# A change to a kernel

A Trainium2 kernel in Tile for eight cores. Each change is traced through the code before it is run; then its result is given, and at the end why.

## The inputs

From the reference program:

~~~python
D_MODEL = 1024
BATCH = 1
SEQ = 256
DEPTH = 2
CHUNK = 64
Q_BLOCK = 128
N_A_LAYERS = DEPTH // 2
N_B_LAYERS = DEPTH - N_A_LAYERS
DIFF_HEAD_DIM = 64
DIFF_V_DIM = 2 * DIFF_HEAD_DIM
DIFF_HEADS = D_MODEL // DIFF_V_DIM
DIFF_WIDTH = DIFF_HEADS * DIFF_V_DIM
MLA_NOPE_DIM = 128
MLA_ROPE_DIM = 64
MLA_V_DIM = 128
MLA_HEADS = D_MODEL // MLA_V_DIM
MLA_Q_RANK = 384
MLA_KV_RANK = 256
ROPE_BASE = 10000.0
N_EXPERTS = 32
N_GROUPS = 8
TOP_K = 2
EXPERT_FF = 256
NORM_EPS = 1e-5
DEEPNORM_ALPHA = (2 * DEPTH) ** 0.25
DEEPNORM_BETA = (8 * DEPTH) ** -0.25
kernel_name = 'hybrid_diffattn_mla_moe_deepnorm'
_drawn_inputs = setup_float32
def setup_float32(seed: int = 0) -> dict:
    key = jax.random.key(0)
    ks = jax.random.split(key, 19)
    d = D_MODEL
    def nrm(k, shape, scale):
        return jax.random.normal(k, shape, dtype=jnp.float32) * scale
    return {
        'x': nrm(ks[0], (BATCH, SEQ, d), 1.0),
        'diff_w_qkv': nrm(ks[1], (N_A_LAYERS, d, 3 * DIFF_WIDTH), d ** -0.5),
        'diff_lambda': nrm(ks[2], (N_A_LAYERS, 4, DIFF_HEAD_DIM), 0.1),
        'diff_subln_g': 1.0 + nrm(ks[3], (N_A_LAYERS, DIFF_V_DIM), 0.01),
        'diff_w_o': nrm(ks[4], (N_A_LAYERS, DIFF_WIDTH, d), DEEPNORM_BETA * DIFF_WIDTH ** -0.5),
        'mla_w_kv_a': nrm(ks[5], (d, MLA_KV_RANK + MLA_ROPE_DIM), d ** -0.5),
        'mla_kv_norm_g': 1.0 + nrm(ks[6], (MLA_KV_RANK,), 0.01),
        'mla_w_kv_b': nrm(ks[7], (MLA_KV_RANK, MLA_HEADS * (MLA_NOPE_DIM + MLA_V_DIM)), MLA_KV_RANK ** -0.5),
        'mla_w_q_a': nrm(ks[8], (N_B_LAYERS, d, MLA_Q_RANK), d ** -0.5),
        'mla_q_norm_g': 1.0 + nrm(ks[9], (N_B_LAYERS, MLA_Q_RANK), 0.01),
        'mla_w_q_b': nrm(ks[10], (N_B_LAYERS, MLA_Q_RANK, MLA_HEADS * (MLA_NOPE_DIM + MLA_ROPE_DIM)), MLA_Q_RANK ** -0.5),
        'mla_w_o': nrm(ks[11], (N_B_LAYERS, MLA_HEADS * MLA_V_DIM, d), DEEPNORM_BETA * (MLA_HEADS * MLA_V_DIM) ** -0.5),
        'router_w': nrm(ks[12], (d, N_EXPERTS), d ** -0.5),
        'router_b': nrm(ks[13], (N_EXPERTS,), 0.01),
        'moe_w_gate': nrm(ks[14], (DEPTH, N_EXPERTS, d, EXPERT_FF), d ** -0.5),
        'moe_w_up': nrm(ks[15], (DEPTH, N_EXPERTS, d, EXPERT_FF), d ** -0.5),
        'moe_w_down': nrm(ks[16], (DEPTH, N_EXPERTS, EXPERT_FF, d), DEEPNORM_BETA * EXPERT_FF ** -0.5),
        'ln_g': 1.0 + nrm(ks[17], (DEPTH, 2, d), 0.01),
        'ln_b': nrm(ks[18], (DEPTH, 2, d), 0.01),
    }
def setup_float32(seed=0):
    import zlib
    import numpy as np
    out = dict(_drawn_inputs(seed))
    spreads = {}
    factors = {'diff_subln_g': 8.0, 'mla_kv_norm_g': 8.0, 'mla_q_norm_g': 8.0}
    for name, (base, spread) in spreads.items():
        noise = np.random.default_rng([zlib.crc32(name.encode()), seed]).standard_normal(out[name].shape)
        drawn = base * np.exp(spread * noise) if base else spread * noise
        out[name] = jnp.asarray(drawn.astype(out[name].dtype))
    for name, factor in factors.items():
        out[name] = (out[name] * factor).astype(out[name].dtype)
    return out
def setup_inputs():
    return {k: jnp.asarray(v).astype(jnp.bfloat16) for k, v in setup_float32(0).items()}
~~~

## The kernel

This version passes the check below. Parts that the changes do not touch are left out, as marked.

~~~python
import math
import numpy as np
import ml_dtypes
import concourse.bass as bass
from concourse import mybir
F32 = mybir.dt.float32
BF = mybir.dt.bfloat16
F16 = mybir.dt.float16
U32 = mybir.dt.uint32
ACT = mybir.ActivationFunctionType
ALU = mybir.AluOpType
AX = mybir.AxisListType
EPS = 1e-5
ALPHA = 4.0 ** 0.25
LAM0 = 0.8 - 0.6 * math.exp(0.0)
QSCALE = 192.0 ** -0.5
GROUPS = [list(range(8))]
CAP = 64
MB = 4
def input_shard_spec():
    c = ("core_a", "core_b", "hbm")
    return {
        "mla_w_kv_b": (None, c),
        "mla_w_q_b": (None, None, c),
        "moe_w_gate": (None, c, None, None),
        "moe_w_up": (None, c, None, None),
        "moe_w_down": (None, c, None, None),
    }
def _bias_table():
    q = np.arange(128)
    out = np.zeros((9, 128, 384), np.float32)
# ... lines 32 to 40 left out
    return out.astype(ml_dtypes.bfloat16)
def _rope_np():
    inv = 10000.0 ** (-np.arange(0, 64, 2, dtype=np.float64) / 64)
    ang = np.arange(256, dtype=np.float64)[None, :] * inv[:, None]
    c, s = np.cos(ang), np.sin(ang)
    return np.concatenate([c, c, -s, s], axis=0).astype(np.float32)
def kernel(tc, ins, outs):
# ... lines 48 to 61 left out
    ):
        def psB(shape=(128, 512), dtype=F32):
            return pp.tile(list(shape), dtype, name="psb", tag="B", bufs=7)
        def after(a, b, sync=True):
            kind = mybir.DependencyClass.Sync if sync else mybir.DependencyClass.NoSync
            why = mybir.DependencyReason.DATA if sync else mybir.DependencyReason.SCHED_ONLY
            tc.add_manual_dep(a.ins, b.ins.name, mybir.DependencyInfo(kind, why))
        def warm(n, dep, src=None):
            src = on512[:] if src is None else src
            w = pp.tile([128, 512], F32, name="warm", tag="W", bufs=1)
            f = src.shape[-1]
            for i in range(n):
                m = nc.tensor.matmul(w[:, 0:f], onesh[:], src, start=True, stop=True, skip_group_check=True)
                if i == 0 and dep is not None:
                    after(m, dep, dep.ins.engine != m.ins.engine)
        chain = []
        stream = []
        def issue(n=None, gate=None, window=4):
            for a in [stream.pop(0) for _ in range(len(stream) if n is None else n)]:
                d = nc.sync.dma_start(out=a[0], in_=a[1])
                if gate is not None:
                    after(d, gate)
                if len(a) == 2:
                    if len(chain) >= window:
                        after(d, chain[-window])
                    chain.append(d)
        onesh = wp.tile([128, 128], F16, name="onesh")
        nc.vector.memset(onesh[:], 1.0)
        onesb = wp.tile([128, 128], BF, name="onesb")
        nc.vector.memset(onesb[:], 1.0)
        ones1 = wp.tile([128, 128], F32, name="ones1")
        nc.vector.memset(ones1[:], 1.0)
        def eye(t, ones):
            nc.gpsimd.affine_select(
                out=t[:], in_=ones[:], pattern=[[1, 128]], compare_op=ALU.is_equal, fill=0.0, base=0, channel_multiplier=-1
            )
        idb = wp.tile([128, 128], BF, name="idb")
        eye(idb, onesb)
        xs = ap.tile([128, 2, 1024], BF, name="xs")
# ... lines 101 to 103 left out
        wqkv = [wp.tile([128, 8, 128], BF, name=f"wqkv{j}") for j in range(3)]
        wsrc = ins["diff_w_qkv"][0].rearrange("(k p) f -> p k f", p=128)
        def load_qkv(j, c):
            nc.sync.dma_start(out=wqkv[j][:, c], in_=wsrc[:, c, bass.ds(pid_sp * 128 + j * 1024, 128)])
        load_qkv(0, slice(0, 8))
        load_qkv(1, slice(0, 4))
        load_qkv(1, slice(4, 8))
        bias0 = wp.tile([128, 384], BF, name="bias0")
        nc.sync.dma_start(out=bias0[:], in_=biasd[bass.ds(pid_sp, 1)].rearrange("o p f -> p (o f)"))
        lamt = wp.tile([128, 2, 2, 64], BF, name="lamt")
# ... lines 114 to 118 left out
        prow = wp.tile([96, 128], BF, name="prow")
        nc.vector.memset(prow[:], 0.0)
        lnr = wp.tile([32, 256], BF, name="lnr")
        wo = wp.tile([128, 8, 1024], BF, name="wo0", tag="wo")
        wosrc = ins["diff_w_o"][0].rearrange("(h p) d -> p h d", p=128)
        rwb = wp.tile([128, 8, 32], BF, name="rwb")
        rb = wp.tile([32, 32], BF, name="rb")
        xq = ap.tile([128, 256], BF, name="xq")
        wqa = wp.tile([128, 8, 384], BF, name="wqa")
        wkva = wp.tile([128, 8, 320], BF, name="wkva")
        csh = wp.tile([128, 32], F32, name="csh")
        c2 = wp.tile([128, 384], F32, name="c2")
        bias1 = wp.tile([128, 384], BF, name="bias1")
        wqb = wp.tile([128, 3, 192], BF, name="wqb")
        wkvb = wp.tile([128, 2, 256], BF, name="wkvb")
        moes = []
        def moe_stream(l):
            ws = [
                (
                    wp.tile([128, 8, 256], BF, name=f"wg{l}{e}", tag="wg", bufs=MB),
                    wp.tile([128, 8, 256], BF, name=f"wu{l}{e}", tag="wu", bufs=MB),
                    wp.tile([128, 2, 1024], BF, name=f"wd{l}{e}", tag="wd", bufs=MB),
                )
                for e in range(4)
            ]
            for e in range(4):
                for i, n in enumerate(("moe_w_gate", "moe_w_up")):
                    src = ins[n][l, e].rearrange("(c p) f -> p c f", p=128)
                    for j in (slice(0, 4), slice(4, 8)):
                        stream.append((ws[e][i][:, j], src[:, j]))
            for e in range(4):
                src = ins["moe_w_down"][l, e].rearrange("(j p) d -> p j d", p=128)
                for j in range(2):
                    stream.append((ws[e][2][:, j], src[:, j]))
            moes.append(ws)
        small = [
            (prow[64:65, :], ins["diff_subln_g"][:, :]),
            (prow[0:32, :], ins["ln_g"].rearrange("l i (c p) -> (l i c) p", p=128)),
            (prow[32:64, :], ins["ln_b"].rearrange("l i (c p) -> (l i c) p", p=128)),
            (prow[65:68, :], ins["mla_q_norm_g"][0].rearrange("(c p) -> c p", p=128)),
            (prow[68:70, :], ins["mla_kv_norm_g"].rearrange("(c p) -> c p", p=128)),
# ... lines 160 to 163 left out
        ]
        small += [(xq[32 * q : 32 * q + 32, :], ins["x"][0][bass.ds(pid_sp * 32, 32), q * 256 : q * 256 + 256]) for q in range(4)]
        for h in range(8):
            stream.append((wo[:, h], wosrc[:, h]))
            stream += [a + (0,) for a in small[2 * h : 2 * h + 2]]
        n_wo = len(stream)
        moe_stream(0)
        for w, n in ((wqa, ins["mla_w_q_a"][0]), (wkva, ins["mla_w_kv_a"])):
            src = n.rearrange("(c p) f -> p c f", p=128)
            for j in (slice(0, 4), slice(4, 8)):
                stream.append((w[:, j], src[:, j]))
        stream += [
            (csh[:], cshd[bass.ds(pid_sp, 1)].rearrange("o p f -> p (o f)")),
            (wkvb[:], ins["mla_w_kv_b"].rearrange("(c p) f -> p c f", p=128)),
# ... lines 178 to 182 left out
        idf = wp.tile([128, 128], F32, name="idf")
        eye(idf, ones1)
        idh = wp.tile([128, 128], F16, name="idh")
        nc.gpsimd.tensor_copy(out=idh[:], in_=idb[:])
        esh = wp.tile([128, 2, 32], F16, name="esh")
        nc.vector.memset(esh[:], 0.0)
        blkf = wp.tile([128, 128], F32, name="blkf")
        pick = wp.tile([32, 8, 4, 32], BF, name="pick")
        pm1 = wp.tile([128, 2], F32, name="pm1")
        nc.vector.memset(pm1[:, 0:1], 1.0)
        nc.vector.memset(pm1[:, 1:2], -1.0)
        eps3 = wp.tile([128, 3], F32, name="eps3")
# ... lines 195 to 197 left out
        mhalf = wp.tile([128, 1], F32, name="mhalf")
        nc.vector.memset(mhalf[:], -0.5)
        nc.scalar.preload_act_table_set("exp_and_others")
        iota2 = wp.tile([128, 2 * CAP], F32, name="iota2")
        nc.gpsimd.iota(iota2[:], [[0, 2], [1, CAP]], base=0, channel_multiplier=0, allow_small_or_imprecise_dtypes=True)
        tri = wp.tile([128, 128], F16, name="tri")
# ... lines 204 to 206 left out
        nc.gpsimd.memset(pick[:], 1.0)
        nc.gpsimd.affine_select(
            out=pick[:], in_=pick[:], pattern=[[-4, 8], [-1, 4], [0, 32]], compare_op=ALU.is_equal, fill=0.0, base=0, channel_multiplier=1
        )
        on512 = wp.tile([128, 512], F16, name="on512")
        nc.gpsimd.memset(on512[:], 1.0)
        warm(24, None, onesh[:])
        i32 = wp.tile([32, 4, 32], BF, name="i32")
        nc.vector.tensor_copy(out=i32[:], in_=idb[0:32, 0:32].unsqueeze(1).to_broadcast([32, 4, 32]))
        i16 = wp.tile([16, 8, 16], BF, name="i16")
        nc.vector.tensor_copy(out=i16[:], in_=idb[0:16, 0:16].unsqueeze(1).to_broadcast([16, 8, 16]))
        bps = psB((128, 144))
        i32f = i32[:].rearrange("k q t -> k (q t)")
        i16f = i16[:].rearrange("k q t -> k (q t)")
        nc.tensor.matmul(bps[:, 0:128], i32f, i32f, start=True, stop=True)
        nc.tensor.matmul(bps[:, 128:144], i16f, i16[:, 0, :], start=True, stop=True)
        nc.scalar.mul(out=blkf[:], in_=bps[:, 0:128], mul=1.0 / 1024)
        for h in range(2):
            nc.scalar.copy(out=esh[:, h, 16 * h : 16 * h + 16], in_=bps[:, 128:144])
        xT = ap.tile([128, 8, 256], BF, name="xT")
# ... lines 227 to 234 left out
        S = [psB((128, 256)) for _ in range(4)]
        KR = [(0, 128), (128, 384)]
        qps = psB((128, 256))
        kps = psB((128, 256))
        for j, ps in ((0, qps), (1, kps)):
            for c in range(8):
                nc.tensor.matmul(ps[:], wqkv[j][:, c, :], xT[:, c, :], start=(c == 0), stop=(c == 7))
        for t, (a, b) in enumerate(KR):
            for cp in range(2):
                nc.tensor.matmul(S[2 * t + cp][:, 0 : b - a], idb[:], bias0[:, a:b], start=True, stop=False, skip_group_check=True)
        qT = ap.tile([128, 256], F32, name="qT")
        kT = ap.tile([128, 256], F32, name="kT")
        nc.scalar.mul(out=qT[:], in_=qps[:], mul=0.125)
        nc.vector.tensor_copy(out=kT[:], in_=kps[:])
        for t, (a, b) in enumerate(KR):
            for cp in range(2):
                r = slice(cp * 64, cp * 64 + 64)
                nc.tensor.matmul(
                    S[2 * t + cp][:, 0 : b - a], qT[r, t * 128 : (t + 1) * 128], kT[r, 0 : b - a], start=False, stop=True, skip_group_check=True
                )
        vp = psB((128, 2, 128))
# ... lines 256 to 260 left out
        v0 = ap.tile([128, 2, 128], F32, name="v0")
        def bct(a, n=8):
            return a.unsqueeze(1).to_broadcast([128, n, 32])
        def bcc(a, n=8):
            return a.unsqueeze(2).to_broadcast([128, n, 32])
        def exchange(dst, src, **kw):
            with tc.collective(replica_groups=GROUPS, shared_outs=[dst], sems=1) as cc:
                (recv,) = cc.sems
                inc = cc.remote_dma_broadcast_einops(dst, src, remote_sem=recv, **kw)
                cc.wait_inc(recv, inc, acquire=[dst])
        ln_sq, ln_mm = [], []
        def ln_stats(st):
            mv = psB((128, 3))
            ln_mm[:] = [nc.tensor.matmul(mv[:], blkf[:], st[:], start=True, stop=True)]
            mvs = kp.tile([128, 3], F32, name="mvs")
            nc.vector.tensor_tensor(out=mvs[:], in0=mv[:], in1=eps3[:], op=ALU.add)
            var = kp.tile([128, 1], F32, name="var")
            nc.vector.scalar_tensor_tensor(
                out=var[:], in0=mvs[:, 0:1], scalar=mvs[:, 1:2], in1=mvs[:, 2:3], op0=ALU.mult, op1=ALU.add
            )
            rstd = kp.tile([128, 1], F32, name="rstd")
            nc.gpsimd.tensor_tensor(out=rstd[:], in0=var[:], in1=mhalf[:], op=ALU.pow)
            return mvs, rstd
        def ln_z(x, ps, alpha_in1=None):
            st = kp.tile([128, 3], F32, name="st")
            z = kp.tile([128, 256], F32, name="z")
            nc.vector.scalar_tensor_tensor(
                out=z[:], in0=x[:], scalar=ALPHA, in1=ps[:], op0=ALU.mult, op1=ALU.add, accum_out=st[:, 0:1]
            )
            nc.gpsimd.tensor_scalar(out=st[:, 1:2], in0=st[:, 0:1], scalar1=-1.0, scalar2=None, op0=ALU.mult)
            junk = kp.tile([128, 256], F32, name="junk")
            ln_sq[:] = [nc.scalar.activation(out=junk[:], in_=z[:], func=ACT.Square, accum_out=st[:, 2:3])]
            return z, st
        def ln_attn(x, ps, l, x1, x1h):
            z, st = ln_z(x, ps)
            zTp = psB((128, 8, 32))
            for j in range(2):
                nc.tensor.transpose(zTp[:, 4 * j : 4 * j + 4, :].rearrange("p q t -> p (q t)"), z[:, j * 128 : (j + 1) * 128], idf[:])
            zT = kp.tile([128, 8, 32], F32, name="zT")
            nc.vector.tensor_copy(out=zT[:], in_=zTp[:])
            mvs, rstd = ln_stats(st)
            L = psB((32, 32))
            for i in range(8):
                nc.tensor.matmul(L[:], zT[:, i, :], grw[l][:, 2 * (i % 4) + i // 4, :], start=(i == 0), stop=(i == 7))
            zg = kp.tile([128, 256], F32, name="zg")
            nc.vector.scalar_tensor_tensor(
                out=zg[:], in0=z[:], scalar=mvs[:, 1:2], in1=gbt[:, 0, 2 * l], op0=ALU.add, op1=ALU.mult
            )
            lg1 = kp.tile([32, 32], F32, name="lg1")
            nc.vector.scalar_tensor_tensor(
                out=lg1[:], in0=grow[l][:], scalar=mvs[0:32, 1:2], in1=L[:], op0=ALU.mult, op1=ALU.add
            )
            lg2 = kp.tile([32, 32], F32, name="lg2")
            nc.vector.scalar_tensor_tensor(
                out=lg2[:], in0=lg1[:], scalar=rstd[0:32, 0:1], in1=brow[l][:], op0=ALU.mult, op1=ALU.add
            )
            x1h_i = nc.vector.scalar_tensor_tensor(
                out=x1h[:], in0=zg[:], scalar=rstd[:, 0:1], in1=gbt[:, 1, 2 * l], op0=ALU.mult, op1=ALU.add
            )
            zs = kp.tile([128, 256], F32, name="zs")
            nc.gpsimd.tensor_scalar(out=zs[:], in0=zg[:], scalar1=rstd[:, 0:1], scalar2=None, op0=ALU.mult)
            nc.gpsimd.tensor_tensor(out=x1[:], in0=zs[:], in1=gbt[:, 1, 2 * l], op=ALU.add)
            ln_sq.append(x1h_i)
            return lg2
        def ln_moe(x1, f, l, dst):
            z, st = ln_z(x1, f)
            mvs, rstd = ln_stats(st)
            zg = kp.tile([128, 256], F32, name="zg")
            nc.vector.scalar_tensor_tensor(
                out=zg[:], in0=z[:], scalar=mvs[:, 1:2], in1=gbt[:, 0, 2 * l + 1], op0=ALU.add, op1=ALU.mult
            )
            nc.vector.scalar_tensor_tensor(
                out=dst[:], in0=zg[:], scalar=rstd[:, 0:1], in1=gbt[:, 1, 2 * l + 1], op0=ALU.mult, op1=ALU.add
            )
        def out_proj(zq, w, lhs):
            first = None
            for n, (h, o) in enumerate(lhs):
                for q in range(4):
                    m = nc.tensor.matmul(
                        zq[32 * q : 32 * q + 32, :], o, w[:, h, q * 256 : q * 256 + 256],
                        start=(n == 0), stop=(n == len(lhs) - 1), skip_group_check=True,
                    )
                    first = first or m
            return first
        def moe(l, lgt, x1h, weights):
            xg = kp.tile([128, 8, 256], F16, name="xg")
            rr = kp.tile([128, 2, 8], F16, name="rr")
            rs = kp.tile([32, 8, 8], F16, name="rs")
            th = kp.tile([32, 8, 4], F32, name="rth")
            nc.scalar.activation(out=th[:].rearrange("p g e -> p (g e)"), in_=lgt[:], func=ACT.Tanh, scale=0.5)
            sel = kp.tile([32, 8, 4], F32, name="sel")
            nc.vector.scalar_tensor_tensor(out=sel[:], in0=th[:], scalar=0.5, in1=rbh[:], op0=ALU.mult, op1=ALU.add)
            hi = kp.tile([32, 8, 2], F32, name="rhi")
            pr = kp.tile([32, 8, 2], F32, name="rpr")
            lo = kp.tile([32, 8, 2], F32, name="rlo")
# ... lines 356 to 358 left out
            t1 = kp.tile([32, 8], F32, name="t1")
            nc.vector.tensor_tensor(out=t1[:], in0=hi[:, :, 0], in1=hi[:, :, 1], op=ALU.add)
            t2 = kp.tile([32, 8], F32, name="t2")
            nc.vector.tensor_tensor(out=t2[:], in0=pr[:, :, 0], in1=pr[:, :, 1], op=ALU.max)
            t3 = kp.tile([32, 8], F32, name="t3")
            nc.vector.tensor_tensor(out=t3[:], in0=hi[:, :, 0], in1=hi[:, :, 1], op=ALU.min)
            t4 = kp.tile([32, 8], F32, name="t4")
            nc.vector.tensor_tensor(out=t4[:], in0=lo[:, :, 0], in1=lo[:, :, 1], op=ALU.max)
            gs = kp.tile([32, 8], F32, name="gs")
            nc.vector.tensor_tensor(out=gs[:], in0=t1[:], in1=t2[:], op=ALU.max)
            sec = kp.tile([32, 8], F32, name="sec")
            nc.vector.tensor_tensor(out=sec[:], in0=t3[:], in1=t4[:], op=ALU.max)
            gm = kp.tile([32, 1], F32, name="gm")
            nc.vector.tensor_reduce(out=gm[:], in_=gs[:], axis=AX.X, op=ALU.max)
            sig = kp.tile([32, 8, 4], F32, name="sig")
            nc.vector.tensor_scalar(out=sig[:], in0=th[:], scalar1=0.5, scalar2=0.5, op0=ALU.mult, op1=ALU.add)
            pk = kp.tile([32, 8, 4], F32, name="pk")
            nc.vector.tensor_tensor(
                out=pk[:], in0=sel[:], in1=sec[:].unsqueeze(2).to_broadcast([32, 8, 4]), op=ALU.is_ge
            )
            ws = kp.tile([32, 8, 4], F32, name="ws")
            nc.vector.tensor_tensor(out=ws[:], in0=pk[:], in1=sig[:], op=ALU.mult)
            cu = kp.tile([32, 8, 4], F32, name="cu")
            ssum = kp.tile([32, 1], F32, name="ssum")
            nc.vector.scalar_tensor_tensor(
                out=cu[:],
                in0=gs[:].unsqueeze(2).to_broadcast([32, 8, 4]),
                scalar=gm[:, 0:1],
                in1=ws[:],
                op0=ALU.is_ge,
                op1=ALU.mult,
                accum_out=ssum[:],
            )
            nc.vector.tensor_scalar(out=rs[:, :, 4], in0=gs[:], scalar1=gm[:, 0:1], scalar2=None, op0=ALU.is_ge)
            rinv = kp.tile([32, 1], F32, name="rinv")
            nc.vector.reciprocal(out=rinv[:], in_=ssum[:])
            nc.gpsimd.memset(rs[:, :, 5:8], 0.0)
            g_rs = nc.vector.tensor_scalar(
                out=rs[:, :, 0:4], in0=cu[:], scalar1=rinv[:, 0:1], scalar2=0.5, op0=ALU.mult, op1=ALU.mult
            )
            with tc.collective(replica_groups=GROUPS, shared_outs=[xg[:], rr[:]], sems=2) as cc:
                sx, sr = cc.sems
                ix = cc.remote_dma_broadcast_einops(xg[:], x1h[:], remote_sem=sx, repeat="R (g t) f -> S (R t) g f", sizes={"g": 8})
                ir = cc.remote_dma_broadcast_einops(rr[:], rs[:], remote_sem=sr, rearrange="R (h t) S f -> S (R t) h f", sizes={"h": 2})
                cc.wait_inc(sr, ir, acquire=[rr[:]])
                cc.wait_inc(sx, ix, acquire=[xg[:]])
            warm(8, ln_sq[1])
            pos = psB((128, 4))
            g_rr = nc.tensor.matmul(pos[:, 0:2], tri[:], rr[:, :, 4], start=True, stop=False, skip_group_check=True)
            nc.tensor.matmul(pos[:, 1:2], onesh[:], rr[:, 0, 4:5], start=False, stop=True, skip_group_check=True)
            nc.tensor.matmul(pos[:, 2:3], onesh[:], rr[:, 0, 4:5], start=True, stop=False, skip_group_check=True)
            nc.tensor.matmul(pos[:, 2:3], onesh[:], rr[:, 1, 4:5], start=False, stop=True, skip_group_check=True)
            off = kp.tile([128, 2], F32, name="off")
            nc.vector.tensor_scalar(out=off[:], in0=rr[:, :, 4], scalar1=-1024.0, scalar2=1024.0, op0=ALU.mult, op1=ALU.add)
            ps_ = kp.tile([128, 2], F32, name="ps_")
            nc.vector.tensor_tensor(out=ps_[:], in0=off[:], in1=pos[:, 0:2], op=ALU.add)
            cnt = kp.tile([1, 1], mybir.dt.int32, name="cnt")
            fs = kp.tile([128, 2, 2, 512], F16, name="fs")
            def one_pass(k):
                if k:
                    nc.vector.tensor_scalar(out=ps_[:], in0=ps_[:], scalar1=float(-CAP), scalar2=None, op0=ALU.add)
                pm = kp.tile([128, 2, 2 * CAP], F16, name="pm")
                for h in range(2):
                    nc.vector.tensor_scalar(out=pm[:, h], in0=iota2[:], scalar1=ps_[:, h : h + 1], scalar2=None, op0=ALU.is_equal)
                xc = kp.tile([128, 8, CAP], F16, name="xc")
                for half in range(2):
# ... lines 425 to 439 left out
                hs = kp.tile([128, 4, 2, CAP], F16, name="hs")
                for e in range(4):
# ... lines 442 to 450 left out
                    tt = kp.tile([128, 2, CAP], F32, name="tt", bufs=2)
                    nc.scalar.activation(out=tt[:], in_=gp[:], func=ACT.Tanh, scale=0.5)
                    if e == 0:
# ... lines 454 to 463 left out
                        wbs = kp.tile([128, 4, CAP], F32, name="wbs")
# ... lines 465 to 468 left out
                        pt = kp.tile([128, 2, 128], F16, name="pt")
                        nc.scalar.copy(out=pt[:], in_=pmt[:])
                    sl = kp.tile([128, 2, CAP], F32, name="sl", bufs=2)
                    nc.vector.scalar_tensor_tensor(
                        out=sl[:], in0=tt[:], scalar=1.0, in1=gp[:], op0=ALU.add, op1=ALU.mult
                    )
                    sw = kp.tile([128, 2, CAP], F32, name="sw", bufs=2)
                    nc.vector.tensor_tensor(
                        out=sw[:], in0=sl[:], in1=wbs[:, e].unsqueeze(1).to_broadcast([128, 2, CAP]), op=ALU.mult
                    )
                    hs0 = nc.vector.tensor_tensor(out=hs[:, e], in0=sw[:], in1=up[:], op=ALU.mult)
                    if e == 0 and k == 0:
                        after(nc.vector.tensor_copy(out=cnt[:], in_=pos[0:1, 2:3]), hs0, False)
                ys = kp.tile([128, 512], F16, name="ys")
                yps = [psB((128, 256)) for _ in range(2)]
                for es_ in ((0,), (1,), (2,), (3,)):
                    for a in range(2):
                        for e in es_:
                            for j in range(2):
                                for n in range(2):
                                    nc.tensor.matmul(
                                        yps[a][n * CAP : (n + 1) * CAP, :],
                                        hs[:, e, j],
                                        weights[e][2][:, j, n * 512 + a * 256 : n * 512 + a * 256 + 256],
                                        start=(e == 0 and j == 0),
                                        stop=(e == 3 and j == 1),
                                        skip_group_check=True,
                                    )
                nc.vector.tensor_copy(out=ys[:, 0:256], in_=yps[0][:])
                nc.scalar.copy(out=ys[:, 256:512], in_=yps[1][:])
                for a in range(2):
                    fp = [psB((128, 2, 256)) for _ in range(2)]
                    for h in range(2):
                        for n in range(2):
                            nc.tensor.matmul(
                                fp[n][:, h],
                                pt[n * CAP : (n + 1) * CAP, h, :],
                                ys[n * CAP : (n + 1) * CAP, a * 256 : a * 256 + 256],
                                start=True,
                                stop=True,
                            )
                    for n in range(2):
                        dst = fs[:, :, n, a * 256 : a * 256 + 256]
                        if k:
                            nc.vector.tensor_tensor(out=dst, in0=dst, in1=fp[n][:], op=ALU.add)
                        elif n == 0:
                            nc.vector.tensor_copy(out=dst, in_=fp[n][:])
                        else:
                            last_fs.append(nc.scalar.copy(out=dst, in_=fp[n][:]))
            last_fs = []
            one_pass(0)
            nreg = nc.values_load(cnt[0:1, 0:1], min_val=0, max_val=256)
            with tc.If(nreg > CAP):
                with tc.For_i(1, 256 // CAP, 1):
                    one_pass(1)
            fr = kp.tile([128, 2, 1024], F16, name="fr")
            exchange(fr[:], fs[:].rearrange("p h n f -> p h (n f)"), rearrange="R (S t) h f -> S (R t) h f")
            fsum = psB((128, 256))
            for h in range(2):
                for q in range(4):
                    nc.tensor.matmul(
                        fsum[32 * q : 32 * q + 32, :], esh[:, h], fr[:, h, q * 256 : q * 256 + 256], start=(h == 0), stop=(h == 1), skip_group_check=True
                    )
            return fsum
        lprod = ap.tile([128, 2, 64], F32, name="lprod")
        nc.gpsimd.tensor_tensor(out=lprod[:], in0=lamt[:, :, 0, :], in1=lamt[:, :, 1, :], op=ALU.mult)
        lsum = ap.tile([128, 2], F32, name="lsum")
        nc.vector.tensor_reduce(out=lsum[:], in_=lprod[:], axis=AX.X, op=ALU.add)
        lexp = ap.tile([128, 2], F32, name="lexp")
        nc.scalar.activation(out=lexp[:], in_=lsum[:], func=ACT.Exp)
        neglam = ap.tile([128, 1], F32, name="neglam")
        nc.vector.tensor_scalar(
            out=neglam[:], in0=lexp[:, 1:2], scalar1=lexp[:, 0:1], scalar2=-LAM0, op0=ALU.subtract, op1=ALU.add
        )
        nm = ap.tile([128, 4], F32, name="nm")
        sm = ap.tile([128, 4], F32, name="sm")
        P = ap.tile([128, 2, 384], F32, name="P")
        am = ap.tile([128, 384], F32, name="am")
        rt = ap.tile([128, 2], F32, name="rt")
        epsS = ap.tile([128, 2], F32, name="epsS")
        aT = ap.tile([128, 384], F32, name="aT")
# ... lines 550 to 556 left out
        nc.scalar.copy(out=v0[:], in_=vp[:])
# ... lines 558 to 572 left out
        par = wp.tile([128, 96], F32, name="par")
# ... lines 574 to 576 left out
        subg = wp.tile([128, 1], F32, name="subg")
        nc.vector.tensor_scalar(out=subg[:], in0=par[:, 64:65], scalar1=1.0 - LAM0, scalar2=None, op0=ALU.mult)
        oss = ap.tile([128, 2], F32, name="oss")
        orstd = ap.tile([128, 2], F32, name="orstd")
        on = ap.tile([128, 2, 128], F32, name="on")
        ojunk = ap.tile([128, 128], F32, name="ojunk")
# ... lines 583 to 592 left out
        osend = ap.tile([128, 8, 2, 32], F16, name="osend")
# ... lines 594 to 604 left out
        orecv = ap.tile([128, 8, 64], F16, name="orecv")
        exchange(orecv[:], osend[:].rearrange("p s h t -> p s (h t)"), rearrange="R p S f -> S p R f")
        gbt = wp.tile([128, 2, 4, 256], BF, name="gbt")
# ... lines 608 to 617 left out
        rbh = wp.tile([32, 8, 4], F32, name="rbh")
# ... lines 619 to 622 left out
        for l in range(2):
            gw = wp.tile([128, 8, 32], F32, name=f"grw{l}")
            gwi = nc.gpsimd.tensor_tensor(out=gw[:], in0=rwb[:], in1=bcc(par[:, l * 16 : l * 16 + 8]), op=ALU.mult)
            after(gwi, pw, False)
            bw = kp.tile([128, 8, 32], F32, name="brw")
            bwi = nc.gpsimd.tensor_tensor(out=bw[:], in0=rwb[:], in1=bcc(par[:, 32 + l * 16 : 32 + l * 16 + 8]), op=ALU.mult)
            after(bwi, gwi, False)
            gbs = kp.tile([128, 2, 32], F32, name="gbs")
# ... lines 631 to 635 left out
            rw_s = wp.tile([32, 2, 32], F32, name=f"rows{l}")
            nc.vector.tensor_copy(out=rw_s[:].rearrange("p a e -> p (a e)"), in_=rows[:])
            grw.append(gw)
            grow.append(rw_s[:, 0])
            brow.append(rw_s[:, 1])
        hps = psB((128, 256))
        first = out_proj(hps, wo, [(h, orecv[:, h, i * 32 : i * 32 + 32]) for h in range(8) for i in range(2)])
        (moe0,) = moes
        x1 = ap.tile([128, 256], F32, name="x1")
        x1h = ap.tile([128, 256], F16, name="x1h")
        lg0 = ln_attn(xq, hps, 0, x1, x1h)
        f0 = moe(0, lg0, x1h, moe0)
        ssf = c2[:, 0:128]
        csq = c2[:, 128:384]
        wo1 = wp.tile([128, 8, 1024], BF, name="wo1", tag="wo")
        wosrc1 = ins["mla_w_o"][0].rearrange("(h p) d -> p h d", p=128)
        stream += [(wo1[:, h], wosrc1[:, h]) for h in range(8)]
        moe_stream(1)
        issue()
        moe1 = moes[1]
        x2 = ap.tile([128, 256], F32, name="x2")
        ln_moe(x1, f0, 0, x2)
        wkr = wp.tile([128, 8, 128], BF, name="wkr")
        wqr = wp.tile([128, 3, 128], BF, name="wqr")
        def rotate(dst, src, o, dep):
            for a, b, n in ((0, o, 64), (64, o + 32, 32), (96, o, 32)):
                after(nc.scalar.copy(out=dst[:, :, a : a + n], in_=src[:, :, b : b + n]), dep, False)
        rotate(wkr, wkva, 256, ln_sq[0])
        warm(4, ln_mm[0])
# ... lines 665 to 668 left out
        x2s = ap.tile([128, 8, 2, 32], F16, name="x2s")
# ... lines 670 to 684 left out
        lraw = ap.tile([128, 6, 32], F32, name="lraw")
        nc.vector.tensor_reduce(out=lraw[:], in_=lat[:].rearrange("p i (h t) -> p i t h", h=2), axis=AX.X, op=ALU.add)
        lsq = ap.tile([128, 5, 32], F32, name="lsq")
        nc.scalar.activation(out=lsq[:, 0:3], in_=lraw[:, 0:3], func=ACT.Square, scale=384.0 ** -0.5)
        nc.scalar.activation(out=lsq[:, 3:5], in_=lraw[:, 3:5], func=ACT.Square, scale=256.0 ** -0.5)
        lss = ap.tile([128, 2, 32], F32, name="lss")
# ... lines 691 to 693 left out
        kcs = ap.tile([128, 32], F32, name="kcs")
# ... lines 695 to 699 left out
        lr = ap.tile([128, 64], F32, name="lr")
        ln = ap.tile([128, 5, 32], F32, name="ln")
# ... lines 702 to 706 left out
        nc.vector.reciprocal(out=lr[:], in_=lr[:])
        lk = ap.tile([128, 192], F16, name="lk")
        lq = ap.tile([128, 192], F16, name="lq")
        lk4 = lk[:, 0:128].rearrange("p (c h t) -> p c h t", c=2, h=2)
        lq4 = lq[:].rearrange("p (c h t) -> p c h t", c=3, h=2)
        nc.scalar.copy(out=lk[:].bitcast(F32)[:, 64:96], in_=krp[:])
# ... lines 713 to 715 left out
        nc.scalar.copy(out=lq4[:, :, 0, :], in_=ln[:, 0:3])
# ... lines 717 to 722 left out
        gk = ap.tile([128, 8, 192], F16, name="gk")
        gq = ap.tile([128, 8, 192], F16, name="gq")
        def u32(t):
            return t[:].rearrange("p r f -> p (r f)").bitcast(U32).rearrange("p (r f) -> p r f", r=8)
        with tc.collective(replica_groups=GROUPS, shared_outs=[u32(gk), u32(gq)], sems=2) as cc:
            s0, s1 = cc.sems
            i0 = cc.remote_dma_broadcast_einops(u32(gk), lk[:].bitcast(U32), remote_sem=s0, repeat="R p f -> S p R f")
            i1 = cc.remote_dma_broadcast_einops(u32(gq), lq[:].bitcast(U32), remote_sem=s1, repeat="R p f -> S p R f")
            cc.wait_inc(s0, i0, acquire=[u32(gk)])
            cc.wait_inc(s1, i1, acquire=[u32(gq)])
        krD = ap.tile([128, 8, 32], F32, name="krD")
        nc.gpsimd.tensor_copy(out=krD[:], in_=gk[:].rearrange("p r f -> p (r f)").bitcast(F32).rearrange("p (r f) -> p r f", r=8)[:, :, 64:96])
        def lat_in(ch, part):
            if ch >= 3:
                o = (ch - 3) * 64 + part * 32
                return gk[:, :, o : o + 32]
            o = ch * 64 + part * 32
            return gq[:, :, o : o + 32]
# ... lines 741 to 746 left out
        k1 = ap.tile([128, 256], F32, name="k1")
# ... lines 748 to 757 left out
        q1 = ap.tile([128, 256], F32, name="q1")
        nc.scalar.mul(out=q1[:], in_=qps1[0][:], mul=QSCALE)
        qr = ap.tile([128, 256], F32, name="qr")
        nc.vector.tensor_tensor(out=qr[:], in0=qps1[1][:], in1=csq, op=ALU.mult)
        ckc = ap.tile([128, 2, 8, 32], F16, name="ckc")
# ... lines 763 to 777 left out
        v1 = ap.tile([128, 2, 128], F16, name="v1")
        nm1 = ap.tile([128, 2], F32, name="nm1")
        sm1 = ap.tile([128, 2], F32, name="sm1")
        P1 = ap.tile([128, 384], F32, name="P1")
        p1 = ap.tile([128, 384], F16, name="p1")
        pT = ap.tile([128, 384], F16, name="pT")
# ... lines 784 to 789 left out
        nc.scalar.copy(out=v1[:], in_=vp1[:])
# ... lines 791 to 800 left out
        os1 = ap.tile([128, 8, 32], F16, name="os1")
        g4 = nc.vector.tensor_copy(out=os1[:].rearrange("p s t -> p (s t)"), in_=oT1[:])
        or1 = ap.tile([128, 8, 32], F16, name="or1")
        exchange(or1[:], os1[:], rearrange="R p S f -> S p R f")
        warm(2, pv1)
        hp1 = psB((128, 256))
        out_proj(hp1, wo1, [(h, or1[:, h, :]) for h in range(8)])
        x3 = ap.tile([128, 256], F32, name="x3")
        x3h = ap.tile([128, 256], F16, name="x3h")
        lg1_ = ln_attn(x2, hp1, 1, x3, x3h)
        f1 = moe(1, lg1_, x3h, moe1)
        x4 = ap.tile([128, 256], BF, name="x4")
        ln_moe(x3, f1, 1, x4)
        og = ap.tile([128, 8, 256], BF, name="og")
        with tc.collective(replica_groups=GROUPS, shared_outs=[og[32 * i : 32 * i + 32] for i in range(4)], sems=4) as cc:
            incs = []
            for i in range(4):
                r = slice(i * 32, i * 32 + 32)
                incs.append(cc.remote_dma_broadcast_einops(og[r], x4[r, :], remote_sem=cc.sems[i], repeat="R p f -> S p R f"))
            for i in range(4):
                cc.wait_inc(cc.sems[i], incs[i], acquire=[og[i * 32 : i * 32 + 32]])
        for g in range(4):
            eng = nc.sync if g % 2 == 0 else nc.scalar
# ... lines 824 to 828 left out
~~~

## The check

Each version is built for the chip and then run in the instruction-level simulator with its race detector on. The run must end, and the outputs must be finite and agree with the reference within bounds. A version can fail by a data race, a semaphore race, a deadlock, NaN or inf, wrong values, a read of memory that it has not written, or a refusal by the build. The simulator fills memory that was never written with NaN and refuses most reads of bytes that still belong to an earlier tile. Tile gives a tile its slot at its first write; tiles of one tag take their slots in the order in which the code first writes them, while other ready work may be reordered; a deadlock over slots is found when the kernel is built. The race detector takes semaphore waits and drains, with what follows from them, as order. Queue order serves between TensorE's matmuls and transposes, except in the row-tile case below; on another engine it does not order a compute instruction's write after an earlier compute instruction's read, whatever the distance. It also counts as data races, when nothing orders them, two engines on one PSUM bank and 32-partition quadrant, reads included; two matmuls from different row tiles of one tiling mode into one bank and quadrant; and two Pool instructions in which different Q7 cores both read or both write the same 16 partitions, the cores being counted from each operand's start partition. A wait on an engine's compute instruction covers its earlier compute instructions. Most reads of SBUF or PSUM bytes last written under another tensor's name are refused, padding included.

## Change 1, to the kernel above

~~~diff
--- before.py
+++ after.py
@@ -76,7 +76,7 @@
                     after(m, dep, dep.ins.engine != m.ins.engine)
         chain = []
         stream = []
-        def issue(n=None, gate=None, window=4):
+        def issue(n=None, gate=None, window=3):
             for a in [stream.pop(0) for _ in range(len(stream) if n is None else n)]:
                 d = nc.sync.dma_start(out=a[0], in_=a[1])
                 if gate is not None:
@@ -165,9 +165,11 @@
         small += [(xq[32 * q : 32 * q + 32, :], ins["x"][0][bass.ds(pid_sp * 32, 32), q * 256 : q * 256 + 256]) for q in range(4)]
         for h in range(8):
             stream.append((wo[:, h], wosrc[:, h]))
-            stream += [a + (0,) for a in small[2 * h : 2 * h + 2]]
+            stream += [a + (0,) for a in small[h : h + 1]]
         n_wo = len(stream)
         moe_stream(0)
+        for i, a in enumerate(small[8:]):
+            stream.insert(n_wo + 2 * i + 1, a + (0,))
         for w, n in ((wqa, ins["mla_w_q_a"][0]), (wkva, ins["mla_w_kv_a"])):
             src = n.rearrange("(c p) f -> p c f", p=128)
             for j in (slice(0, 4), slice(4, 8)):
@@ -213,6 +215,8 @@
         warm(24, None, onesh[:])
         i32 = wp.tile([32, 4, 32], BF, name="i32")
         nc.vector.tensor_copy(out=i32[:], in_=idb[0:32, 0:32].unsqueeze(1).to_broadcast([32, 4, 32]))
+        i32f2 = wp.tile([32, 4, 32], F32, name="i32f2")
+        nc.gpsimd.tensor_scalar(out=i32f2[:], in0=i32[:], scalar1=2.0, scalar2=None, op0=ALU.mult)
         i16 = wp.tile([16, 8, 16], BF, name="i16")
         nc.vector.tensor_copy(out=i16[:], in_=idb[0:16, 0:16].unsqueeze(1).to_broadcast([16, 8, 16]))
         bps = psB((128, 144))
@@ -244,8 +248,8 @@
                 nc.tensor.matmul(S[2 * t + cp][:, 0 : b - a], idb[:], bias0[:, a:b], start=True, stop=False, skip_group_check=True)
         qT = ap.tile([128, 256], F32, name="qT")
         kT = ap.tile([128, 256], F32, name="kT")
-        nc.scalar.mul(out=qT[:], in_=qps[:], mul=0.125)
-        nc.vector.tensor_copy(out=kT[:], in_=kps[:])
+        qTi = nc.scalar.mul(out=qT[:], in_=qps[:], mul=0.125)
+        kTi = nc.vector.tensor_copy(out=kT[:], in_=kps[:])
         for t, (a, b) in enumerate(KR):
             for cp in range(2):
                 r = slice(cp * 64, cp * 64 + 64)
@@ -281,12 +285,17 @@
             rstd = kp.tile([128, 1], F32, name="rstd")
             nc.gpsimd.tensor_tensor(out=rstd[:], in0=var[:], in1=mhalf[:], op=ALU.pow)
             return mvs, rstd
-        def ln_z(x, ps, alpha_in1=None):
+        def ln_z(x, ps, rinv=None):
             st = kp.tile([128, 3], F32, name="st")
             z = kp.tile([128, 256], F32, name="z")
-            nc.vector.scalar_tensor_tensor(
-                out=z[:], in0=x[:], scalar=ALPHA, in1=ps[:], op0=ALU.mult, op1=ALU.add, accum_out=st[:, 0:1]
-            )
+            if rinv is None:
+                nc.vector.scalar_tensor_tensor(
+                    out=z[:], in0=x[:], scalar=ALPHA, in1=ps[:], op0=ALU.mult, op1=ALU.add, accum_out=st[:, 0:1]
+                )
+            else:
+                nc.vector.scalar_tensor_tensor(
+                    out=z[:], in0=ps[:], scalar=rinv[:, 0:1], in1=x[:], op0=ALU.mult, op1=ALU.add, accum_out=st[:, 0:1]
+                )
             nc.gpsimd.tensor_scalar(out=st[:, 1:2], in0=st[:, 0:1], scalar1=-1.0, scalar2=None, op0=ALU.mult)
             junk = kp.tile([128, 256], F32, name="junk")
             ln_sq[:] = [nc.scalar.activation(out=junk[:], in_=z[:], func=ACT.Square, accum_out=st[:, 2:3])]
@@ -322,8 +331,8 @@
             nc.gpsimd.tensor_tensor(out=x1[:], in0=zs[:], in1=gbt[:, 1, 2 * l], op=ALU.add)
             ln_sq.append(x1h_i)
             return lg2
-        def ln_moe(x1, f, l, dst):
-            z, st = ln_z(x1, f)
+        def ln_moe(xa, f, l, dst):
+            z, st = ln_z(xa, *f)
             mvs, rstd = ln_stats(st)
             zg = kp.tile([128, 256], F32, name="zg")
             nc.vector.scalar_tensor_tensor(
@@ -370,31 +379,23 @@
             nc.vector.tensor_tensor(out=sec[:], in0=t3[:], in1=t4[:], op=ALU.max)
             gm = kp.tile([32, 1], F32, name="gm")
             nc.vector.tensor_reduce(out=gm[:], in_=gs[:], axis=AX.X, op=ALU.max)
-            sig = kp.tile([32, 8, 4], F32, name="sig")
-            nc.vector.tensor_scalar(out=sig[:], in0=th[:], scalar1=0.5, scalar2=0.5, op0=ALU.mult, op1=ALU.add)
             pk = kp.tile([32, 8, 4], F32, name="pk")
             nc.vector.tensor_tensor(
                 out=pk[:], in0=sel[:], in1=sec[:].unsqueeze(2).to_broadcast([32, 8, 4]), op=ALU.is_ge
             )
             ws = kp.tile([32, 8, 4], F32, name="ws")
-            nc.vector.tensor_tensor(out=ws[:], in0=pk[:], in1=sig[:], op=ALU.mult)
-            cu = kp.tile([32, 8, 4], F32, name="cu")
+            nc.vector.scalar_tensor_tensor(out=ws[:], in0=th[:], scalar=1.0, in1=pk[:], op0=ALU.add, op1=ALU.mult)
             ssum = kp.tile([32, 1], F32, name="ssum")
+            nc.vector.tensor_scalar(out=rs[:, :, 4], in0=gs[:], scalar1=gm[:, 0:1], scalar2=None, op0=ALU.is_ge)
+            nc.gpsimd.memset(rs[:, :, 5:8], 0.0)
             nc.vector.scalar_tensor_tensor(
-                out=cu[:],
+                out=rs[:, :, 0:4],
                 in0=gs[:].unsqueeze(2).to_broadcast([32, 8, 4]),
                 scalar=gm[:, 0:1],
                 in1=ws[:],
                 op0=ALU.is_ge,
                 op1=ALU.mult,
                 accum_out=ssum[:],
-            )
-            nc.vector.tensor_scalar(out=rs[:, :, 4], in0=gs[:], scalar1=gm[:, 0:1], scalar2=None, op0=ALU.is_ge)
-            rinv = kp.tile([32, 1], F32, name="rinv")
-            nc.vector.reciprocal(out=rinv[:], in_=ssum[:])
-            nc.gpsimd.memset(rs[:, :, 5:8], 0.0)
-            g_rs = nc.vector.tensor_scalar(
-                out=rs[:, :, 0:4], in0=cu[:], scalar1=rinv[:, 0:1], scalar2=0.5, op0=ALU.mult, op1=ALU.mult
             )
             with tc.collective(replica_groups=GROUPS, shared_outs=[xg[:], rr[:]], sems=2) as cc:
                 sx, sr = cc.sems
@@ -408,12 +409,15 @@
             nc.tensor.matmul(pos[:, 1:2], onesh[:], rr[:, 0, 4:5], start=False, stop=True, skip_group_check=True)
             nc.tensor.matmul(pos[:, 2:3], onesh[:], rr[:, 0, 4:5], start=True, stop=False, skip_group_check=True)
             nc.tensor.matmul(pos[:, 2:3], onesh[:], rr[:, 1, 4:5], start=False, stop=True, skip_group_check=True)
+            rsum = psB((128, 1))
+            rsm = nc.tensor.matmul(rsum[:], i32f2[:].rearrange("k q t -> k (q t)"), ssum[:], start=True, stop=True)
+            after(rsm, g_rr, False)
             off = kp.tile([128, 2], F32, name="off")
             nc.vector.tensor_scalar(out=off[:], in0=rr[:, :, 4], scalar1=-1024.0, scalar2=1024.0, op0=ALU.mult, op1=ALU.add)
             ps_ = kp.tile([128, 2], F32, name="ps_")
             nc.vector.tensor_tensor(out=ps_[:], in0=off[:], in1=pos[:, 0:2], op=ALU.add)
             cnt = kp.tile([1, 1], mybir.dt.int32, name="cnt")
-            fs = kp.tile([128, 2, 2, 512], F16, name="fs")
+            fs = kp.tile([128, 2, 2, 2, 256], F16, name="fs")
             def one_pass(k):
                 if k:
                     nc.vector.tensor_scalar(out=ps_[:], in0=ps_[:], scalar1=float(-CAP), scalar2=None, op0=ALU.add)
@@ -478,22 +482,23 @@
                     )
                     hs0 = nc.vector.tensor_tensor(out=hs[:, e], in0=sw[:], in1=up[:], op=ALU.mult)
                     if e == 0 and k == 0:
+                        rinv = kp.tile([128, 1], F32, name="rinv")
+                        after(nc.vector.reciprocal(out=rinv[:], in_=rsum[:]), hs0, False)
+                        rinvs.append(rinv)
                         after(nc.vector.tensor_copy(out=cnt[:], in_=pos[0:1, 2:3]), hs0, False)
                 ys = kp.tile([128, 512], F16, name="ys")
                 yps = [psB((128, 256)) for _ in range(2)]
-                for es_ in ((0,), (1,), (2,), (3,)):
-                    for a in range(2):
-                        for e in es_:
-                            for j in range(2):
-                                for n in range(2):
-                                    nc.tensor.matmul(
-                                        yps[a][n * CAP : (n + 1) * CAP, :],
-                                        hs[:, e, j],
-                                        weights[e][2][:, j, n * 512 + a * 256 : n * 512 + a * 256 + 256],
-                                        start=(e == 0 and j == 0),
-                                        stop=(e == 3 and j == 1),
-                                        skip_group_check=True,
-                                    )
+                for e, a in ((0, 0), (0, 1), (1, 0), (1, 1), (2, 0), (3, 0), (2, 1), (3, 1)):
+                    for j in range(2):
+                        for n in range(2):
+                            nc.tensor.matmul(
+                                yps[a][n * CAP : (n + 1) * CAP, :],
+                                hs[:, e, j],
+                                weights[e][2][:, j, n * 512 + a * 256 : n * 512 + a * 256 + 256],
+                                start=(e == 0 and j == 0),
+                                stop=(e == 3 and j == 1),
+                                skip_group_check=True,
+                            )
                 nc.vector.tensor_copy(out=ys[:, 0:256], in_=yps[0][:])
                 nc.scalar.copy(out=ys[:, 256:512], in_=yps[1][:])
                 for a in range(2):
@@ -508,34 +513,46 @@
                                 stop=True,
                             )
                     for n in range(2):
-                        dst = fs[:, :, n, a * 256 : a * 256 + 256]
+                        dst = fs[:, a, :, n]
                         if k:
                             nc.vector.tensor_tensor(out=dst, in0=dst, in1=fp[n][:], op=ALU.add)
                         elif n == 0:
                             nc.vector.tensor_copy(out=dst, in_=fp[n][:])
                         else:
-                            last_fs.append(nc.scalar.copy(out=dst, in_=fp[n][:]))
-            last_fs = []
+                            nc.scalar.copy(out=dst, in_=fp[n][:])
+            rinvs = []
             one_pass(0)
             nreg = nc.values_load(cnt[0:1, 0:1], min_val=0, max_val=256)
             with tc.If(nreg > CAP):
                 with tc.For_i(1, 256 // CAP, 1):
                     one_pass(1)
-            fr = kp.tile([128, 2, 1024], F16, name="fr")
-            exchange(fr[:], fs[:].rearrange("p h n f -> p h (n f)"), rearrange="R (S t) h f -> S (R t) h f")
+            fr = kp.tile([128, 2, 2, 512], F16, name="fr")
+            with tc.collective(replica_groups=GROUPS, shared_outs=[fr[:, a] for a in range(2)], sems=2) as cc:
+                incs = []
+                for a in range(2):
+                    incs.append(
+                        cc.remote_dma_broadcast_einops(
+                            fr[:, a], fs[:, a].rearrange("p h n f -> p h (n f)"), remote_sem=cc.sems[a], rearrange="R (S t) h f -> S (R t) h f"
+                        )
+                    )
+                for a in range(2):
+                    cc.wait_inc(cc.sems[a], incs[a], acquire=[fr[:, a]])
             fsum = psB((128, 256))
-            for h in range(2):
-                for q in range(4):
-                    nc.tensor.matmul(
-                        fsum[32 * q : 32 * q + 32, :], esh[:, h], fr[:, h, q * 256 : q * 256 + 256], start=(h == 0), stop=(h == 1), skip_group_check=True
-                    )
-            return fsum
+            for a in range(2):
+                for h in range(2):
+                    for n in range(2):
+                        q = 2 * n + a
+                        nc.tensor.matmul(
+                            fsum[32 * q : 32 * q + 32, :], esh[:, h], fr[:, a, h, n * 256 : n * 256 + 256], start=(h == 0), stop=(h == 1), skip_group_check=True
+                        )
+            return fsum, rinvs[0]
         lprod = ap.tile([128, 2, 64], F32, name="lprod")
         nc.gpsimd.tensor_tensor(out=lprod[:], in0=lamt[:, :, 0, :], in1=lamt[:, :, 1, :], op=ALU.mult)
         lsum = ap.tile([128, 2], F32, name="lsum")
-        nc.vector.tensor_reduce(out=lsum[:], in_=lprod[:], axis=AX.X, op=ALU.add)
+        lsi = nc.vector.tensor_reduce(out=lsum[:], in_=lprod[:], axis=AX.X, op=ALU.add)
+        after(lsi, kTi, False)
         lexp = ap.tile([128, 2], F32, name="lexp")
-        nc.scalar.activation(out=lexp[:], in_=lsum[:], func=ACT.Exp)
+        after(nc.scalar.activation(out=lexp[:], in_=lsum[:], func=ACT.Exp), qTi, False)
         neglam = ap.tile([128, 1], F32, name="neglam")
         nc.vector.tensor_scalar(
             out=neglam[:], in0=lexp[:, 1:2], scalar1=lexp[:, 0:1], scalar2=-LAM0, op0=ALU.subtract, op1=ALU.add
@@ -644,6 +661,8 @@
         x1 = ap.tile([128, 256], F32, name="x1")
         x1h = ap.tile([128, 256], F16, name="x1h")
         lg0 = ln_attn(xq, hps, 0, x1, x1h)
+        xa0 = ap.tile([128, 256], F32, name="xa0")
+        nc.gpsimd.tensor_scalar(out=xa0[:], in0=x1[:], scalar1=ALPHA, scalar2=None, op0=ALU.mult)
         f0 = moe(0, lg0, x1h, moe0)
         ssf = c2[:, 0:128]
         csq = c2[:, 128:384]
@@ -654,7 +673,7 @@
         issue()
         moe1 = moes[1]
         x2 = ap.tile([128, 256], F32, name="x2")
-        ln_moe(x1, f0, 0, x2)
+        ln_moe(xa0, f0, 0, x2)
         wkr = wp.tile([128, 8, 128], BF, name="wkr")
         wqr = wp.tile([128, 3, 128], BF, name="wqr")
         def rotate(dst, src, o, dep):
@@ -808,9 +827,11 @@
         x3 = ap.tile([128, 256], F32, name="x3")
         x3h = ap.tile([128, 256], F16, name="x3h")
         lg1_ = ln_attn(x2, hp1, 1, x3, x3h)
+        xa1 = ap.tile([128, 256], F32, name="xa1")
+        nc.gpsimd.tensor_scalar(out=xa1[:], in0=x3[:], scalar1=ALPHA, scalar2=None, op0=ALU.mult)
         f1 = moe(1, lg1_, x3h, moe1)
         x4 = ap.tile([128, 256], BF, name="x4")
-        ln_moe(x3, f1, 1, x4)
+        ln_moe(xa1, f1, 1, x4)
         og = ap.tile([128, 8, 256], BF, name="og")
         with tc.collective(replica_groups=GROUPS, shared_outs=[og[32 * i : 32 * i + 32] for i in range(4)], sems=4) as cc:
             incs = []
~~~

### Trace

**Step 1. The hunks in order.**
- `issue` default window goes 4 to 3.
- `small` is spread one per `wo` row; `small[8:]` is inserted among the `moe_stream(0)` entries.
- `i32f2` is new: wp, [32,4,32] F32, 512 bytes per partition, Pool write.
- `qTi` and `kTi` name two existing instructions.
- `ln_z` and `ln_moe` get an optional `rinv` operand and a prescaled input.
- Routing: `sig`, `cu` and the old `rinv` go; `rs[:, :, 0:4]` holds unnormalized weights; `ssum` stays.
- `rsum` is new: one tag B bank, one fp32 matmul. `fs` becomes [128,2,2,2,256].
- A [128,1] `rinv` is made in the first pass at e=0.
- The `yps` matmul order changes.
- `dst`, `fr` and the return exchange split by `a`, on two semaphores.
- `lsum` and `lexp` get NoSync edges.
- `xa0` and `xa1` are new in ap, 1 KiB each, Pool writes.

**Step 2. Stream list.** Each of eight trips appends one `wo` row and one small entry, so if `small` has at least 8 entries `n_wo` is 16. `moe_stream(0)` appends 4·4 + 4·2 = 24 entries, giving 40. Insertions land at 17, 19, 21 and so on, each index inside the list. The old slices reached `small[0:16]`; the new pair reaches all of it, so nothing is dropped. Inserted tuples have length 3 and so skip `chain`.

Could `xq` now be loaded after its first read in the code? `xq` is the tail of `small`, so some or all of its four loads fall behind `n_wo`. The early `issue` call is in left-out lines and cannot be inspected. The printed reader is `ln_attn(xq, hps, 0, ...)`, just ahead of `moe(0, ...)`, which reads the weights of the same stretch. This stays a residual risk, not a finding.

**Step 3. Window.** `after(d, chain[-3])` is applied when `len(chain) >= 3`. At chained DMA 3, `chain[-3]` is DMA 0; at chained DMA 20 it is DMA 17. Every edge points backwards, so the chain has no cycle of its own.

**Step 4. Scale algebra.** Formerly the weight was sig/Σsig·0.5. Now `ws` is (th+1)·pk = 2·sig·pk, and `accum_out=ssum[:]` gives Σ2sig over the chosen group. `i32f2` is 2·identity repeated four times, so `rsum[32q+t]` = 2·ssum[t] = 4Σsig. Its reciprocal times 2·sig is 0.5·sig/Σsig, as before. Does the row index agree? `fsum` row 32q+t is own token t at column block q, and `rinv` is read on that partition. The factor is per token and comes after sums linear in the weights, so it commutes. The largest weight rises from 0.5 to 2, which leaves ample fp16 room for activations of this scale.

**Step 5. Routing operands.** The final routing instruction has in0 a broadcast of `gs`, a [32,1] fp32 scalar and in1 `ws`, all SBUF from partition 0, so no quadrant mismatch arises. Its output is fp16 in SBUF; the accumulator destination is fp32. Columns 0:4 come from this instruction, 4 from `is_ge`, and 5:8 from the Pool memset: all bytes of `rs` are written before the send. The removed `g_rs` and `last_fs` have no printed reader; one in a left-out line cannot be ruled out.

**Step 6. `rsum` matmul.** Stationary is [32,128] fp32, moving [32,1] fp32, output [128,1] fp32 in its own bank. Both operands start at partition 0. Its K is 32, unlike that of the K=128 `pos` matmuls; could that collide? `psB` hands it another tile, and two live tiles never share a bank. `after(rsm, g_rr, False)` points to an earlier TensorE instruction. The `i32f2` input `i32` is written just above, and Tile supplies the cross-engine wait.

**Step 7. Slots of tag B.** Seven slots. `pos` lives until the `cnt` copy, and `rsum` until the reciprocal; both are placed after `hs0`. Does `hs0` need more slots than remain? It needs `gp` and `up`, making four held if each has a bank. The weight broadcast and `pmt` go to SBUF through `wbs` and `pt`, whose tiles do not need `hs0`. Six at once still fit seven, and later tiles can wait for `hs0` without holding it up. Lines 425 to 463 are partly left out, but the printed consumers show no eighth holder. Tag W adds the eighth bank. No cycle appears.

**Step 8. `rinv` lifetime.** `one_pass(0)` writes it once; `one_pass(1)` skips the block because k is 1. `rinvs = []` is bound before the first call, so the closure finds it. Layer 1's tile is first written long after layer 0's `ln_moe` reader in the code, and no edge of layer 0 points at it.

**Step 9. `yps` order.** For a=0 the e sequence is 0,1,2,3; for a=1 it is also 0,1,2,3, interleaved. `start` fires at e=0, j=0 once per n. With n=0 on partitions 0–63 and n=1 on 64–127, the zero regions are disjoint quadrants, as the Trainium skill's "PSUM — Partial Sum Buffer" describes. The two `a` tiles are separate banks. The last writes are e=3, j=1, so both sums complete.

**Step 10. `fs`, `fr` and `fsum` indexing.** `fs[:, a, :, n]` is [128,2,256], matching `fp[n]`. `fs[:, a]` flattened is [128,2,512] with column n·256+f, matching `fr[:, a]`. The old q block was column n·512+a·256, hence q=2n+a. By hand: a=0,n=0 gives 0; a=0,n=1 gives 2; a=1,n=0 gives 1; a=1,n=1 gives 3. Each q is one quadrant, started at h=0 and stopped at h=1. Does the outer `a` break a group? For a=0 the quadrants are 0 and 2, for a=1 they are 1 and 3, so no start clears an open sum. K is 128 throughout, so row tiles do not differ.

**Step 11. The split exchange.** Each send has its own semaphore: `remote_sem=cc.sems[a]`, and the wait is `cc.wait_inc(cc.sems[a], incs[a], acquire=[fr[:, a]])`. Increments for the two halves therefore cannot stand in for each other. Both halves appear in `shared_outs`, and together they cover every byte the matmuls read. The overflow pass, if taken, updates both halves before the sends in code order.

**Step 12. LayerNorm input.** With `rinv` given, z = fsum·rinv + xa, with xa = ALPHA·x1. Only `ps` is in PSUM; `x` and `rinv` are SBUF, so the one-PSUM-input rule holds. `xa0` is a Pool read of a Pool result: the skill's "GPSIMD Engine Reference" denies that consecutive Pool instructions are a barrier between cores, but both start at partition 0 on 128 partitions, so each core reads its own rows, and Tile tracks the dependence. `ln_attn` still receives unscaled `x2`, with `rinv` None.

**Step 13. Added edges and space.** `lsi` after `kTi` is Vector behind Vector; `lexp` after `qTi` is Scalar behind Scalar. Both targets precede in code, and neither `qT` nor `kT` uses `lsum`. Named growth is about 2.5 KiB less the small removed tiles; the full total cannot be formed.

**Step 14. Weighing.** No printed line leads to a failure. The riskiest new access is the read of `fr[:, a, h, ...]`, closed by `acquire=[fr[:, a]]` on its own semaphore. Next come the later `xq` loads, whose issue point is unseen, then possible unseen uses of the removed names. The forecast is that the version passes.

Verdict before the run: it passes the check (chance of passing: 80 in 100).

### Result

The version passed the check.

## Why change 1 passed

A near version deadlocked:

~~~text
concourse.bass_interp.DeadlockException: Deadlock detected!
Tile wg10_1212 (needed by I-1232, InstDMACopy from kernel.py::81) is waiting for a slot of tag 'wg' of pool 'wts' (bufs=4); all of that tag's slots are held by wg00_144, wg01_147, wg02_150, wg03_153.
Tile wu10_1213 (needed by I-1234, InstDMACopy from kernel.py::81) is waiting for a slot of tag 'wu' of pool 'wts' (bufs=4); all of that tag's slots are held by wu00_145, wu01_148, wu02_151, wu03_154.
If the tiles on a line above must be live at the same time, raise bufs= for their tag or give some of them another tag.
[cut]
~~~

From that version to this one:

~~~diff
--- before.py
+++ after.py
@@ -405,6 +405,4 @@
                 cc.wait_inc(sx, ix, acquire=[xg[:]])
             warm(8, ln_sq[1])
-            rsum = psB((128, 1))
-            rsm = nc.tensor.matmul(rsum[:], i32f2[:].rearrange("k q t -> k (q t)"), ssum[:], start=True, stop=True)
             pos = psB((128, 4))
             g_rr = nc.tensor.matmul(pos[:, 0:2], tri[:], rr[:, :, 4], start=True, stop=False, skip_group_check=True)
@@ -412,4 +410,6 @@
             nc.tensor.matmul(pos[:, 2:3], onesh[:], rr[:, 0, 4:5], start=True, stop=False, skip_group_check=True)
             nc.tensor.matmul(pos[:, 2:3], onesh[:], rr[:, 1, 4:5], start=False, stop=True, skip_group_check=True)
+            rsum = psB((128, 1))
+            rsm = nc.tensor.matmul(rsum[:], i32f2[:].rearrange("k q t -> k (q t)"), ssum[:], start=True, stop=True)
             after(rsm, g_rr, False)
             off = kp.tile([128, 2], F32, name="off")
~~~

The easiest place to break was the order in which `pos` and `rsum` are first written. Both come from `psB`, so both carry tag `B`. Tile gives a tile its slot at its first write, and tiles of one tag are first written in code order; that is the rule stated with the check. `after(rsm, g_rr, False)` makes `rsm`, the first writer of `rsum`, wait for `g_rr`, the first writer of `pos`. Here `g_rr` is written first and `rsm` follows the `pos` matmuls, so edge and slot order agree.

The near version differs only in placing `rsum = psB((128, 1))` and `rsm = ...` ahead of `pos = psB((128, 4))`. Then `pos` had to take its slot after `rsum`, while `rsum`'s first write waited for `g_rr`. That is a cycle whatever the number of free banks.

The printed message names `wg10_1212` and `wu10_1213`, with the four slots of each tag held by layer 0's weights. Those are likely downstream: layer 0's expert matmuls sit behind the stuck pair and never release their weights. The cut message does not show the `B` pair. Tile found this while building, so no program reached a chip.

The trace in hindsight. The forecast was right. Step 6 came nearest to the deciding point: it noted that `g_rr` is "an earlier TensorE instruction", but drew nothing from it about slots. Step 7 settled the deadlock question by counting holders, "Six at once still fit seven", and did not compare the edge with the order of first writes; the count would have come out the same for the version that deadlocked. Step 2's `xq` loads, Step 5's removed names and Step 7's holder count rested partly on left-out lines. The pass settles, for the simulator, that no slot cycle exists, that `xq` is written before it is read, and that no unseen line needs `g_rs` or `last_fs`.

To carry over. When a manual dependency joins the first writers of two tiles with one tag, check that it points the same way as the code order of those first writes; counting free slots does not reveal this cycle.
